# A change to a kernel

A Trainium2 kernel in raw Bass. Each change is traced through the code before it is run; then its result is given, and at the end why.

## The inputs

From the reference program:

~~~python
D_MODEL = 1024
BATCH = 1
SEQ = 2048
DEPTH = 1
DEC_BATCH = 8
DEC_SEQ = 4
PAST_LEN = 16384
PAGE_SIZE = 128
W_A = D_MODEL // 2
HGRN_EXPAND = 128
H_A = W_A // HGRN_EXPAND
DK = HGRN_EXPAND
DV = W_A // H_A
CHUNK = 32
W_B = D_MODEL // 2
POOL_WINDOWS = (2, 4, 8, 16)
N_POOL_GROUPS = len(POOL_WINDOWS)
G_B = W_B // N_POOL_GROUPS
POOL_BUF = max(POOL_WINDOWS) - 1
D_IN = 4 * W_A + 2 * W_B + 2 * D_MODEL
EPS = 1e-6
kernel_name = 'hgrn2_pool_gated_hybrid_step'
_drawn_inputs = setup_inputs
def setup_inputs(seed: int = 0) -> dict:
    key = jax.random.key(seed)
    ks = jax.random.split(key, 14)
    nrm = lambda k, s: jax.random.normal(k, s, jnp.float32)
    return {
        'x_prompt': nrm(ks[0], (BATCH, SEQ, D_MODEL)),
        'x_sample': nrm(ks[1], (DEC_BATCH, DEC_SEQ, D_MODEL)),
        'state_hgrn': 0.5 * nrm(ks[2], (DEPTH, DEC_BATCH, H_A, DK, DV)),
        'state_pool': nrm(ks[3], (DEPTH, DEC_BATCH, POOL_BUF, W_B)),
        'norm_g': 1.0 + 0.02 * nrm(ks[4], (DEPTH, D_MODEL)),
        'w_in': nrm(ks[5], (DEPTH, D_MODEL, D_IN)) * D_MODEL ** -0.5,
        'lb_logits': 0.1 * nrm(ks[6], (DEPTH + 1, W_A)),
        'hgrn_norm_g': 1.0 + 0.02 * nrm(ks[7], (DEPTH, DV)),
        'w_proj_a': nrm(ks[8], (DEPTH, W_A, D_MODEL)) * W_A ** -0.5,
        'w_pool': nrm(ks[9], (DEPTH, N_POOL_GROUPS, G_B, G_B)) * G_B ** -0.5,
        'pool_scale': 1.0 + 0.1 * nrm(ks[10], (DEPTH, W_B)),
        'w_proj_b': nrm(ks[11], (DEPTH, W_B, D_MODEL)) * W_B ** -0.5,
        'w_out': nrm(ks[12], (DEPTH, D_MODEL, D_MODEL)) * D_MODEL ** -0.5,
        'final_norm_g': 1.0 + 0.02 * nrm(ks[13], (D_MODEL,)),
    }
def setup_inputs(seed=0):
    import zlib
    import numpy as np
    out = dict(_drawn_inputs(seed))
    spreads = {}
    factors = {}
    for name, (base, spread) in spreads.items():
        noise = np.random.default_rng([zlib.crc32(name.encode()), seed]).standard_normal(out[name].shape)
        drawn = base * np.exp(spread * noise) if base else spread * noise
        out[name] = __import__('jax').numpy.asarray(drawn.astype(out[name].dtype))
    for name, factor in factors.items():
        out[name] = (out[name] * factor).astype(out[name].dtype)
    return out
~~~

## The kernel

This version passes the check below. Parts that the changes do not touch are left out, as marked.

~~~python
from contextlib import ExitStack
import numpy as np
import concourse.bass as bass
from concourse import mybir
F32 = mybir.dt.float32
F32R = mybir.dt.float32r
U32 = mybir.dt.uint32
ALU = mybir.AluOpType
ACT = mybir.ActivationFunctionType
P = 128
D = 1024
KD = D // P
SEQ = 2048
NB, NT = 8, 4
SAMPLE = NB * NT
T = 416
TILES = (SEQ + SAMPLE) // T
H = 4
G = 4
CHUNK = 32
NG = 3
PT = T - SAMPLE
BUF = 15
WINDOWS = (2, 4, 8, 16)
EPS = 1e-6
QSCALE = float(P) ** -0.5
RAW = 2
RING = 4
AHEAD = RING - 1
UNITS = [(kind, h) for h in range(H) for kind in "fqig"]
# ... lines 31 to 36 left out
NU = len(UNITS)
SLOT = {u: s for s, u in enumerate(UNITS)}
ACCS = []
for _kind, _i in UNITS:
    ACCS += [("ya", _i), ("yb", _i)] if _kind == "y" else [(_kind, _i)]
NA = len(ACCS)
ACC = {a: n for n, a in enumerate(ACCS)}
NZ = 4
LAST_ACC = [ACC[("yb", i)] if kind == "y" else ACC[(kind, i)] for kind, i in UNITS]
MIX_SLOT = {22: 0, 23: 1, 25: 2, 26: 3}
XSQ_SLOT = {28 + 2 * k: k for k in range(KD)}
XNORM = 46
H_SLOT = {47 + k: k for k in range(KD)}
# ... lines 50 to 63 left out
C_NG, C_GN, C_PS, C_FG, C_LB = 0, 8, 9, 13, 21
C_N = 29
Y_ORDER = [k for _, k in sorted([(4 * h + 13, h) for h in range(H)]
                                + [(s + 0.5, 4 + g) for s, g in MIX_SLOT.items()])]
MASKS = 18
ZEROED = 7
LN_EXP = "natural_log_exp_and_others"
LB_STEPS = 8
PE_WARM = (28, 14)
POOL_OUT = 3
RC_FIRST = G + 1
YNORM = 4
def step_kernel(nc, xT, w_all, consts, w_pool, s_in, buf_in, yT, sp_out, pp_out, ss_out, ps_out):
    with ExitStack() as ctx:
        start = (int(nc.sbuf_base) + 63) // 64 * 64
        top = [start]
        def put(name, shape, dt=F32, at=None, parts=P):
            size = 4 * int(np.prod(shape))
            if at is None:
                at = top[0]
                top[0] += (size + 31) // 32 * 32
            return nc.alloc_sbuf_tensor_at(name, [parts, *shape], dt, offset=at)
        def region(size):
            at = top[0]
            top[0] += (size + 31) // 32 * 32
            return at
        B = 4 * T
# ... lines 91 to 103 left out
        hg = [r1 + i * B for i in range(16)] + [r2 + i * B for i in range(8)] + [own, own + B]
# ... lines 105 to 107 left out
        sf = [buf["sf0"], buf["sf1"]]
        qf = [buf["qf0"], buf["qf1"]]
        kin = [buf["kin0"], buf["kin1"]]
# ... lines 111 to 139 left out
                                                               ("y", r3 + 6 * B))}
        xrs = xsq[0]
        xr_at = region(KD * B)
        xres = put("xres", [KD, T], F32, xr_at)
        s0 = [put(f"s0_{i}", [NB, P], F32, at) for i, at in enumerate((r3 + 4 * 4 * P, xr_at))]
        snew = [put(f"snew{i}", [NB, P], F32, at) for i, at in enumerate((r3 + 4 * B, xr_at + 4 * NB * P))]
        ktm = put("ktm", [4, P])
        vtm = put("vtm", [4, P])
        vms = [put(f"vms{i}", [4, P]) for i in range(2)]
        kj2 = put("kj2", [NG, 2, CHUNK])
        kj3 = put("kj3", [NG, 3, CHUNK])
        kj4 = put("kj4", [NG, 4, CHUNK])
        q4 = [put(f"q4_{i}", [NG, 4, CHUNK]) for i in range(2)]
        dprev = put("dprev", [NG, 4])
        dfirst = put("dfirst", [NG, 4])
        dq = put("dq", [NG, 4])
        dg = put("dg", [NG])
        at_sb = put("at_sb", [T])
        ats = put("ats", [SAMPLE])
        carry = put("carry", [H, P])
        EXT = BUF + T
        ext = put("ext", [G, EXT])
        exts = put("exts", [G, NB, BUF + NT])
        pas = put("pas", [NB, BUF + NT])
        pbs = put("pbs", [NB, BUF + NT])
# ... lines 165 to 172 left out
        ones_r = put("ones_r", [P], F32R)
# ... lines 174 to 180 left out
        Z = [ctx.enter_context(nc.psum_tensor(f"Z{i}", [P, 512], F32)) for i in range(NZ)]
        B4, B5, B6, B7 = [ctx.enter_context(nc.psum_tensor(f"B{i}", [P, 512], F32)) for i in range(4, 8)]
        def sem(name):
            return ctx.enter_context(nc.semaphore(name))
# ... lines 185 to 190 left out
        acc_done, tv_done, tk_done, sc_done = sem("acc_done"), sem("tv_done"), sem("tk_done"), sem("sc_done")
        p_done, o_done, ssq_done, mix_done = sem("p_done"), sem("o_done"), sem("ssq_done"), sem("mix_done")
        xssq_done, yssq_done = sem("xssq_done"), sem("yssq_done")
        whi_made, sq_made, sg_made, sb_made = sem("whi_made"), sem("sq_made"), sem("sg_made"), sem("sb_made")
        logf_made, exp_made, osq_made, rst_made = sem("logf_made"), sem("exp_made"), sem("osq_made"), sem("rst_made")
        xsq_made, xrs_made, hhi_made = sem("xsq_made"), sem("xrs_made"), sem("hhi_made")
        yhi_made, mhi_made, ysq_made, yrs_made = sem("yhi_made"), sem("mhi_made"), sem("ysq_made"), sem("yrs_made")
        yln_made, lbe_made = sem("yln_made"), sem("lbe_made")
        wlo_made, kin_made, b_made, d_made = sem("wlo_made"), sem("kin_made"), sem("b_made"), sem("d_made")
        q_made, s_made, s0_copied, og_made = sem("q_made"), sem("s_made"), sem("s0_copied"), sem("og_made")
        t1_made, ylo_made, rc_used, pooled_made = sem("t1_made"), sem("ylo_made"), sem("rc_used"), sem("pooled_made")
        hist_kept, ybm_made, mul_made, mlo_made = sem("hist_kept"), sem("ybm_made"), sem("mul_made"), sem("mlo_made")
        h32_made, hlo_made, y_made, vms_made = sem("h32_made"), sem("hlo_made"), sem("y_made"), sem("vms_made")
        lb_made, zeroed, ptmp_made = sem("lb_made"), sem("zeroed"), sem("ptmp_made")
        x0_summed, gained = sem("x0_summed"), sem("gained")
        kj_made, dq_made, ktm_made = sem("kj_made"), sem("dq_made"), sem("ktm_made")
        ssplit, xsplit, ysplit = sem("ssplit"), sem("xsplit"), sem("ysplit")
        ssplit_hi, xsplit_hi, ysplit_hi = sem("ssplit_hi"), sem("xsplit_hi"), sem("ysplit_hi")
        k_made, win_made, merged = sem("k_made"), sem("win_made"), sem("merged")
        xacc_made, yacc_made, masks = sem("xacc_made"), sem("yacc_made"), sem("masks")
        y_made_pool = sem("y_made_pool")
        z_read = [sem(f"z_read{i}") for i in range(NZ)]
        b4_read, b5_read = sem("b4_read"), sem("b5_read")
        def first(t):
            return isinstance(t, int) and t == 0
        def nth(t, per, i):
            return t * per + (i + 1)
        def acc_ready(t, kind, i):
            return nth(t, NA, ACC[(kind, i)])
        def z_bank(kind, i):
            return Z[ACC[(kind, i)] % NZ]
        def z_sem(kind, i):
            return z_read[ACC[(kind, i)] % NZ]
        def z_done(t, kind, i):
            return nth(t, NA // NZ, ACC[(kind, i)] // NZ)
        def b4_done(t, use, h):
            return nth(t, len(B4_USES), B4_USES.index((use, h))) + 1
        def b5_done(t, use, h):
            return nth(t, len(B5_USES), B5_USES.index((use, h)))
        def landed(t, n):
            return 16 * (t * (NU // RAW) + n // RAW + 1)
        def s_value(t, last, h, i):
            return t * 4 * H + h * (NG + NB if last else 4) + i + 1
        def p_value(t, last, h, i):
            return t * H + h * (3 if last else 1) + i + 1
        def win_value(t, last, g, level, sample=False):
            before = sum(range(1, g + 1)) * (2 if last else 1)
            return t * 10 + before + (2 * level + sample if last else level) + 1
        def pooled_value(t, last, g):
            return t * G + g + 1
        block = ctx.enter_context(nc.Block())
        @block.sync
        def _(sp):
# ... lines 244 to 251 left out
            def tile(t, last):
                for s in range(NU):
                    n = s + RAW
                    if n < NU or not last:
                        sp.wait_ge(wlo_made, nth(t, NU, s))
                        sp.dma_start(wraw[n % RAW][:], w_all[n % NU]).then_inc(w_landed[n % RAW], 16)
                    if s == 29 and not last:
                        sp.wait_ge(ylo_made, nth(t, 8, 7))
                        sp.dma_start(xin[:], xT[t + 1]).then_inc(xin_landed, 16)
                    if s == 11 and not first(t):
                        y_store(t - 1)
                    if s == 6 and last:
                        sp.wait_ge(ysplit, t)
                        sp.dma_start(s0[0][:], s_in[0]).then_inc(s0_landed[0], 16)
                    if s == 14 and last:
                        sp.wait_ge(y_stored, 16 * (TILES - 1))
                        sp.dma_start(s0[1][:], s_in[1]).then_inc(s0_landed[1], 16)
                    if last and s in (15, 19, 23, 27):
                        h = (s - 15) // 4
                        sp.wait_ge(s_made, s_value(t, last, h, NG + NB - 1))
                        sp.dma_start(ss_out[h], snew[min(h, 1)][:]).then_inc(snew_stored, 16)
                        if h < 2:
                            sp.wait_ge(o_done, nth(t, H, h))
                            sp.dma_start(s0[h][:], s_in[h + 2]).then_inc(s0_landed[h], 16)
                    if s == 32:
                        if last:
                            sp.wait_ge(snew_stored, 16 * H)
                        else:
                            sp.wait_ge(y_stored, t * 16)
                        sp.dma_start(xres[:], xT[t]).then_inc(xres_landed, 16)
                if last:
                    sp.dma_start(sp_out, carry[:]).then_inc(ends_stored, 16)
                    sp.wait_ge(ybm_made, nth(t, G, G - 1))
                    sp.dma_start(pp_out, ext[:, :, PT:PT + BUF]).then_inc(ends_stored, 16)
                    sp.dma_start(ps_out, exts[:, :, :, NT:NT + BUF]).then_inc(ends_stored, 16)
                    parts = [(POOL_OUT, POOL_OUT + 2), (0, 2), (POOL_OUT + 2, KD - 1), (KD - 1, KD), (2, POOL_OUT)]
                    for lo, hi in parts:
                        if hi <= POOL_OUT:
                            sp.wait_ge(y_made_pool, hi)
                        else:
                            sp.wait_ge(y_made, t * KD + hi - POOL_OUT)
                        sp.dma_start(yT[t, :, lo:hi, :], xres[:, lo:hi, :]).then_inc(y_stored, 16)
                    sp.wait_ge(ends_stored, 48)
                    sp.wait_ge(snew_stored, 16 * H)
                    sp.wait_ge(y_stored, 16 * (TILES - 1 + len(parts)))
            def y_store(t):
                sp.wait_ge(y_made, nth(t, KD, KD - 1))
                sp.dma_start(yT[t], xres[:]).then_inc(y_stored, 16)
            tile(0, False)
            with sp.Fori(1, TILES - 1) as t:
                tile(t, False)
            tile(TILES - 1, True)
        @block.tensor
        def _(pe):
            def three(out, parts, k_rhs, first, final):
                (wh, wl), (xh, xl) = parts, k_rhs
                pe.matmul(out, wh, xh, start=first, stop=False)
                pe.matmul(out, wh, xl, start=False, stop=False)
                return pe.matmul(out, wl, xh, start=False, stop=final)
            def small(t, last, s):
                for h in range(H):
                    base = 4 * h
                    if s == base + 12:
                        pe.wait_ge(ssplit, nth(t, H, h))
                        pe.wait_ge(b4_read, b4_done(t, "ssq", h) - 1)
                        sum_squares(B4, "head").then_inc(ssq_done, 1)
                    if s == base + 6:
                        pe.wait_ge(z_sem("i", h), z_done(t, "i", h))
                        pe.wait_ge(b5_read, b5_done(t, "tv", h) - 1)
                        transposes(B5, vt, tv_done, vt)
                    if s == base + 7:
                        pe.wait_ge(kj_made, nth(t, 6 * H, 6 * h + 5))
                        if not h:
                            pe.wait_ge(ybm_made, t * G)
                        elif last:
                            pe.wait_ge(s_made, s_value(t, last, h - 1, NG + 3))
                        else:
                            pe.wait_ge(ktm_made, nth(t, H, h - 1))
                        transposes(B7, kj4[:].rearrange("p g j n -> p (g j n)"), tk_done, e4)
                        pe.wait_ge(q_made, nth(t, 3 * H, 3 * h + 1))
                        pe.wait_ge(k_made, nth(t, 2 * H, 2 * h + 1))
                        pe.wait_ge(b4_read, b4_done(t, "scores", h) - 1)
                        for g in range(NG):
                            c = slice(g * P, (g + 1) * P)
# ... lines 336 to 338 left out
                                     kj3[:, g].rearrange("p j n -> p (j n)"))[j]
                                c = slice(g * P + j * CHUNK, g * P + (j + 1) * CHUNK)
                                pe.matmul(B4[0:j * CHUNK, c], k, q2[h % 2][:, c], start=True, stop=True)
                        pe.matmul(B4[0:SAMPLE, PT:T], e2[:, PT:T], e1[:, PT:T], start=True,
                                  stop=True).then_inc(sc_done, 1)
                    if s == base + 8:
                        pe.wait_ge(ktm_made, nth(t, H, h))
                        pe.wait_ge(b5_read, b5_done(t, "tv", h))
                        if h:
                            pe.wait_ge(s_made, s_value(t, last, h - 1, NG + NB - 1 if last else 3))
                        else:
                            pe.wait_ge(ybm_made, t * G)
                        for g in range(NG):
                            mm = pe.matmul(B6[:, g * P:(g + 1) * P], ktm[:, g, :], vtm[:, g, :], start=True, stop=True)
                        if not last:
                            mm = pe.matmul(B6[:, 3 * P:4 * P], ktm[0:CHUNK, 3, :], vtm[0:CHUNK, 3, :], start=True,
                                           stop=True)
                        mm.then_inc(p_done, 1)
                        if last:
                            pe.wait_ge(vms_made, 2 * h + 1)
# ... lines 359 to 361 left out
                    if s == base + 9 and last:
                        pe.wait_ge(s_made, s_value(t, last, h, NG - 1))
                        pe.wait_ge(vms_made, 2 * h + 2)
                        sample_products(B6, vms[1])
                if s in MIX_SLOT:
                    g = MIX_SLOT[s]
                    pe.wait_ge(pooled_made, pooled_value(t, last, g))
                    if g == 1:
                        pe.wait_ge(ktm_made, nth(t, H, H - 1))
                    if g < 2:
                        pe.wait_ge(s_made, s_value(t, last, H - 1, NG + NB - 1 if last else 3))
                    else:
                        pe.wait_ge(ybm_made, nth(t, G, g - 2))
                    pe.matmul((B6, B7)[g % 2][:, 0:T], wpl[:, g, :], pooled[g % 2][:], start=True,
                              stop=True).then_inc(mix_done, 1)
                if s == XNORM and not last:
                    pe.wait_ge(b4_read, b4_done(t, "xssq", 0) - 1)
                    pe.wait_ge(xsplit, t + 1)
                    sum_squares(B4, "x").then_inc(xssq_done, 1)
                if s == YNORM and not first(t):
                    y_squares(t - 1, False)
            def transposes(bank, src, done, rest):
                for g in range(NG):
                    pe.transpose(bank[:, g * P:(g + 1) * P], src[:, g * P:(g + 1) * P], ident[:])
                pe.transpose(bank[0:SAMPLE, 3 * P:4 * P], rest[:, PT:T], ident[:]).then_inc(done, 1)
            def sample_products(bank, v):
                pe.matmul(bank[:], ktm[0:SAMPLE, 3, :], v[0:SAMPLE], start=True, stop=True).then_inc(p_done, 1)
            def y_squares(t, last):
                pe.wait_ge(ysplit, t + 1)
                pe.wait_ge(b5_read, b5_done(t, "yssq", 0) - 1)
                mm = sum_squares(B5, "y", not last)
                if last:
                    pe.wait_ge(ysq_made, nth(t, KD, KD - 1))
                    mm = pe.matmul(B5[:, 0:T], ones_r[:].bitcast(F32), ysq[(KD - 1) % 2][:], start=False, stop=True)
                mm.then_inc(yssq_done, 1)
            def sum_squares(bank, what, final=True):
                pe.matmul(bank[:, 0:T], ones_r[:], sqh[:], start=True, stop=False)
                return pe.matmul(bank[:, 0:T], ones_r[:], sql[what][:], start=False, stop=final)
            def outputs(t, last, h):
                pe.wait_ge(b4_read, b4_done(t, "scores", h))
                pe.wait_ge(b5_read, b5_done(t, "o", h) - 1)
                for g in range(3):
                    c = slice(g * P, (g + 1) * P)
                    pe.matmul(B5[:, c], vtm[:, g, :], at_sb[:, c], start=(g == 0), stop=False,
                              skip_group_check=True)
                a3 = ats[0:SAMPLE, :] if last else at_sb[0:SAMPLE, PT:T]
                pe.matmul(B5[:, PT:T], vtm[0:SAMPLE, 3, :], a3, start=False, stop=False,
                          skip_group_check=True)
                pe.wait_ge(s_made, s_value(t, last, h, NG - 1))
                pe.wait_ge(s0_copied, nth(t, H, h))
                pe.wait_ge(q_made, nth(t, 3 * H, 3 * h + 2))
                for g in range(NG):
                    pe.matmul(B5[:, g * P:(g + 1) * P], s_all[:, g, :],
                              q4[h % 2][:, g].rearrange("p j n -> p (j n)"), start=False, stop=False,
                              skip_group_check=True)
                if not last:
                    mm = pe.matmul(B5[:, PT:T], s_all[:, 3, :], q2[h % 2][:, PT:T], start=False, stop=True,
                                   skip_group_check=True)
                if last:
                    pe.wait_ge(s0_landed[h % 2], 16 * (h // 2 + 1))
                    for b in range(NB):
                        c = PT + b * NT
                        mm = pe.matmul(B5[:, c:c + NT], s0[h % 2][:, b, :], q2[h % 2][:, c:c + NT],
                                       start=False, stop=(b == NB - 1), skip_group_check=True)
                mm.then_inc(o_done, 1)
            def product(t, s, acc, blocks):
                opened(t, acc)
                out = Z[ACC[acc] % NZ][:, 0:T]
                for i, (k, hi, lo, ready, value) in enumerate(blocks):
                    if ready is not None:
                        pe.wait_ge(ready, value)
                    mm = part(s, out, k, hi, lo, i == 0, i == len(blocks) - 1)
                mm.then_inc(acc_done, 1)
            def opened(t, acc):
                n = ACC[acc]
                pe.wait_ge(z_read[n % NZ], t * (NA // NZ) + n // NZ)
            def part(s, out, k, hi, lo, first, final):
                c = slice(k * P, (k + 1) * P)
                return three(out, (whi[s % RING][:, c], wlo[s % RING][:, c]), (hi[:], lo[:]), first, final)
            def tile(t, last):
                for s, (kind, i) in enumerate(UNITS):
                    small(t, last, s)
                    if first(t) and s < 2:
                        if s == 0:
                            first_units()
                        continue
                    pe.wait_ge(wlo_made, nth(t, NU, s))
                    if kind == "y":
                        def ready(k):
                            return (ylo_made, nth(t, 8, Y_ORDER.index(k))) if i == 0 else (None, None)
                        product(t, s, ("ya", i), [(k, yhi[k], ylo[k], *ready(k)) for k in range(4)])
                        product(t, s, ("yb", i), [(k, yhi[k], ylo[k], *ready(k)) for k in range(4, 8)])
                    elif kind == "out" and i < 2:
                        if i == 0:
                            pe.wait_ge(wlo_made, nth(t, NU, s + 1))
                            for u in range(2):
                                opened(t, ("out", u))
                                for k in range(KD - 1):
                                    if u == 0:
                                        pe.wait_ge(mlo_made, nth(t, KD, k))
                                    part(s + u, Z[ACC[("out", u)] % NZ][:, 0:T], k, mhi[k], mlo[k], k == 0, False)
                            pe.wait_ge(mlo_made, nth(t, KD, KD - 1))
                            for u in range(2):
                                part(s + u, Z[ACC[("out", u)] % NZ][:, 0:T], KD - 1, mhi[KD - 1], mlo[KD - 1], False,
                                     True).then_inc(acc_done, 1)
                    elif kind == "out":
                        product(t, s, (kind, i), [(k, mhi[k], mlo[k], None, None) for k in range(KD)])
                    else:
                        product(t, s, (kind, i), [
                            (k, hhi[k], hlo[k], *((hlo_made, nth(t, KD, k)) if s == 0 else (None, None)))
                            for k in range(KD)])
                if last:
                    y_squares(t, True)
            def warm(n):
                for _ in range(n):
                    pe.matmul(B7[:, 0:3 * P], ones_r[:], ones_r[:].unsqueeze(1).broadcast_to([P, 3, P]), start=True,
                              stop=True)
            def first_units():
                for u in range(2):
                    pe.wait_ge(wlo_made, u + 1)
                    for k in range(KD):
                        if u == 0:
                            pe.wait_ge(hhi_made, k + 1)
                        c = slice(k * P, (k + 1) * P)
                        pe.matmul(Z[u][:, 0:T], whi[u][:, c], hhi[k][:], start=(k == 0), stop=False)
                        pe.matmul(Z[u][:, 0:T], wlo[u][:, c], hhi[k][:], start=False, stop=False)
                for k in range(KD):
                    pe.wait_ge(hlo_made, k + 1)
                    for u in range(2):
                        mm = pe.matmul(Z[u][:, 0:T], whi[u][:, k * P:(k + 1) * P], hlo[k][:], start=False,
                                       stop=(k == KD - 1))
                        if k == KD - 1:
                            mm.then_inc(acc_done, 1)
            pe.wait_ge(zeroed, ZEROED)
            warm(PE_WARM[0])
            for i in range(2):
                pe.wait_ge(x0_summed, KD - 3 + i)
                mm = pe.matmul(B4[:, 0:T], ones_r[:].bitcast(F32), h0[i][:], start=(i == 0), stop=(i == 1))
            mm.then_inc(xssq_done, 1)
            warm(PE_WARM[1])
            pe.wait_ge(masks, MASKS)
            pe.wait_ge(wpl_landed, 16)
            tile(0, False)
            with pe.Fori(1, TILES - 1) as t:
                tile(t, False)
            tile(TILES - 1, True)
        @block.scalar
        def _(act):
            def split(t, s_or_n):
                n = s_or_n
                act.wait_ge(w_landed[n % RAW], landed(t, n))
                act.activation(whi[n % RING][:], wraw[n % RAW][:], ACT.Copy).then_inc(whi_made, 1)
            def x_square(t, k):
                if k == 0:
                    act.wait_ge(xin_landed, 16 * t + 16)
                if k >= 3:
                    act.wait_ge(xacc_made, nth(t, KD - 1, k - 3))
                act.activation(xacc[:] if k == 0 else xsq[k % 2][:], xin[:, k, :],
                               ACT.Square).then_inc(xsq_made, 1)
            def x_norm(value):
                act.wait_ge(xssq_done, value)
                act.activation(xrs[:], B4[:, 0:T], ACT.Ln, bias=eps_t[:], scale=1.0 / D).then_inc(b4_read, 1)
            def x_norm_exp(value, b4_value):
                act.wait_ge(b4_read, b4_value)
                act.activation(xrs[:], xrs[:], ACT.Exp, scale=-0.5).then_inc(xrs_made, 1)
            def h_hi(value, k, src=None):
                act.wait_ge(h32_made, (value - 1) * KD + k + 1)
                act.activation(hhi[k][:], (src or h32[k % 2])[:], ACT.Copy).then_inc(hhi_made, 1)
            def sigmoid(t, kind, i, out, done):
                act.wait_ge(acc_done, acc_ready(t, kind, i))
                act.activation(out[:], z_bank(kind, i)[:, 0:T], ACT.Sigmoid).then_inc(done, 1)
# ... lines 533 to 543 left out
            def head_norm(t, h):
                act.wait_ge(ssq_done, nth(t, H, h))
                act.activation(rst[:], B4[:, 0:T], ACT.Ln, bias=eps_t[:], scale=1.0 / P).then_inc(b4_read, 1)
                act.wait_ge(b4_read, b4_done(t, "ssq", h))
                act.activation(rst[:], rst[:], ACT.Exp, scale=-0.5).then_inc(rst_made, 1)
            def tile(t, last):
                for s in range(NU):
# ... lines 551 to 555 left out
                    for h in range(H):
# ... lines 557 to 560 left out
                        if s == 4 * h + 3:
                            act.wait_ge(acc_done, acc_ready(t, "i", h))
                            act.activation(vt[:], z_bank("i", h)[:, 0:T], ACT.Copy).then_inc(z_sem("i", h), 1)
                        if s == 4 * h + 4:
                            sigmoid(t, "g", h, ga[h % 3], sg_made)
                        if s == 4 * h + 6:
                            act.wait_ge(tv_done, nth(t, H, h))
                            act.activation(vtm[:, 0:3, :], B5[:, 0:3 * P].rearrange("p (g v) -> p g v", v=P), ACT.Copy)
                            act.activation(vtm[0:SAMPLE, 3, :], B5[0:SAMPLE, 3 * P:4 * P],
                                           ACT.Copy).then_inc(b5_read, 1)
                        if s == 4 * h + 9:
                            act.wait_ge(o_done, nth(t, H, h))
                            act.activation(osq[:], B5[:, 0:T], ACT.Square).then_inc(osq_made, 1)
                            act.activation(o_sb[:], B5[:, 0:T], ACT.Copy).then_inc(b5_read, 1)
                        if s == 4 * h + 13:
                            act.wait_ge(og_made, nth(t, H, h))
                            act.activation(yhi[h][:], og[h % 2][:], ACT.Copy).then_inc(yhi_made, 1)
                    if s % 4 == 0 and 4 <= s <= 24:
                        act.preload_act_table_set(LN_EXP)
# ... lines 580 to 585 left out
                    for g in range(G):
                        if s == 17 + 2 * g:
# ... lines 588 to 590 left out
                            if last:
                                act.activation(ext[:, g, BUF:BUF + PT], z[:, 0:PT], ACT.Copy)
                                act.activation(exts[:, g, :, BUF:BUF + NT],
                                               z[:, PT:T].rearrange("p (b n) -> p b n", n=NT),
                                               ACT.Copy).then_inc(z_sem("u", g), 1)
                            else:
                                act.activation(ext[:, g, BUF:EXT], z[:, 0:T], ACT.Copy).then_inc(z_sem("u", g), 1)
                        if s == 18 + 2 * g:
                            if g == 3:
                                act.wait_ge(ylo_made, nth(t, 8, Y_ORDER.index(4)))
                            sigmoid(t, "b", g, bg[g % 3], sb_made)
                    if s in MIX_SLOT:
# ... lines 603 to 627 left out
            def y_norm(t):
                act.wait_ge(yssq_done, t + 1)
                act.activation(yrs[:], B5[:, 0:T], ACT.Ln, bias=eps_t[:], scale=1.0 / D).then_inc(b5_read, 1)
                act.wait_ge(b5_read, b5_done(t, "yssq", 0))
                act.activation(yrs[:], yrs[:], ACT.Exp, scale=-0.5).then_inc(yrs_made, 1)
            def y_square(t, j):
                act.wait_ge(z_sem("out", j), z_done(t, "out", j))
                if j >= 3:
                    act.wait_ge(yacc_made, nth(t, KD - 1, j - 3))
                act.activation(yacc[:] if j == 0 else ysq[j % 2][:], xres[:, j, :], ACT.Square).then_inc(ysq_made, 1)
# ... lines 638 to 660 left out
        def _(dve):
            def split(t, n):
                dve.wait_ge(whi_made, nth(t, NU, n))
                dve.tensor_tensor(wlo[n % RING][:], wraw[n % RAW][:], whi[n % RING][:].bitcast(F32),
                                  ALU.subtract).then_inc(wlo_made, 1)
# ... lines 666 to 678 left out
            def gated(t, kind, i, out, made, scalar):
                dve.wait_ge(made, nth(t, 4, i))
                dve.scalar_tensor_tensor(out=out[:], in0=z_bank(kind, i)[:, 0:T], scalar=scalar, in1=out[:],
                                         op0=ALU.mult, op1=ALU.mult).then_inc(z_sem(kind, i), 1)
            def sums(t, last, h):
                dve.wait_ge(logf_made, nth(t, H, h))
                parts = [(0, PT, CHUNK, smask[:, 0:PT]), (PT, T, NT, smask_s[:])] if last else [(0, T, CHUNK, smask[:])]
                for lo, hi, n, mask in parts:
                    ins = dve.tensor_tensor_scan(bc[:, lo:hi], mask, logf[:, lo:hi], 0.0, ALU.mult, ALU.add)
                ins.then_inc(b_made, 1)
                dve.wait_ge(b_made, nth(t, H, h))
                for out, at, sign in ((dd, 0, 1), (dl, 1, -1)):
                    for lo, hi, n, _ in parts:
                        v = bc[:, lo:hi].rearrange("p (c n) -> p c n", n=n)
                        m = n // 2 if at == 0 else n - 1
                        r = v[:, :, m:m + 1].broadcast_to([P, (hi - lo) // n, n])
                        o = out[:, lo:hi].rearrange("p (c n) -> p c n", n=n)
                        a, b = (v, r) if sign == 1 else (r, v)
                        ins = dve.tensor_tensor(o, a, b, ALU.subtract)
                    ins.then_inc(d_made, 1)
# ... lines 699 to 716 left out
            def chunk_decay(h):
                return e3[h % 2][:, 0:PT].rearrange("p (g j n) -> p g j n", g=NG, n=CHUNK)[:, :, :, CHUNK - 1]
            def scores(t, last, h):
                dve.wait_ge(sc_done, nth(t, H, h))
                dve.wait_ge(o_done, t * H + h)
                if h == 0:
                    dve.wait_ge(s_made, t * H * 4)
                dve.tensor_copy(s_all[:, 0, :], carry[:, h, :]).then_inc(s0_copied, 1)
                dve.copy_predicated(at_sb[:, 0:PT], cmask[:].bitcast(U32).rearrange("p a b -> p (a b)"),
                                    B4[:, 0:PT])
                out3, mask3 = (ats[0:SAMPLE, :], cmask_s[0:SAMPLE]) if last else (
                    at_sb[0:SAMPLE, PT:T], cmask[0:SAMPLE, 0:1, 0:SAMPLE])
                dve.copy_predicated(out3, mask3.bitcast(U32).rearrange("p a b -> p (a b)"),
                                    B4[0:SAMPLE, PT:T]).then_inc(b4_read, 1)
            def decayed_keys(t, h):
                dve.wait_ge(k_made, nth(t, 2 * H, 2 * h + 1))
                k2 = e4[:, 0:PT].rearrange("p (g j n) -> p g j n", g=NG, n=CHUNK)
                src = k2[:, :, 0:1, :]
                for j, out in ((1, kj2), (2, kj3), (3, kj4)):
                    d = chunk_decay(h)[:, :, j:j + 1]
                    if j > 1:
                        dve.wait_ge(kj_made, nth(t, 6 * H, 6 * h + 2 * j - 3))
                    dve.tensor_tensor(out[:, :, 0:j, :].rearrange("p g j n -> p g (j n)"),
                                      src.rearrange("p g j n -> p g (j n)"),
                                      d.broadcast_to([P, NG, j * CHUNK]), ALU.mult).then_inc(kj_made, 1)
                    dve.tensor_copy(out[:, :, j, :], k2[:, :, j, :]).then_inc(kj_made, 1)
                    src = out[:]
# ... lines 744 to 753 left out
            def updates(t, last, h):
                for g in range(NG if last else NG + 1):
                    update(t, last, h, g)
                if last:
                    for b in range(4):
                        sample_update(t, h, b)
# ... lines 760 to 792 left out
            def merge(t, j):
                for acc, gate, out, n in (("ya", gA, mA, 0), ("yb", gB, mB, 1)):
                    dve.wait_ge(acc_done, acc_ready(t, acc, j))
                    dve.wait_ge(z_sem("m" + acc[1], j), z_done(t, "m" + acc[1], j))
                    dve.tensor_tensor(out[j % 2][:], z_bank(acc, j)[:, 0:T], gate[j % 3][:],
                                      ALU.mult).then_inc(z_sem(acc, j), 1)
            def merged_rest(t, j):
                dve.wait_ge(mhi_made, nth(t, KD, j))
                dve.tensor_tensor(mlo[j][:], mA[j % 2][:], mhi[j][:].bitcast(F32), ALU.subtract).then_inc(mlo_made, 1)
            def residual(t, j):
                if j == 0:
                    dve.wait_ge(xres_landed, 16 * t + 16)
                dve.wait_ge(acc_done, acc_ready(t, "out", j))
                dve.tensor_tensor(xres[:, j, :], z_bank("out", j)[:, 0:T], xres[:, j, :],
                                  ALU.add).then_inc(z_sem("out", j), 1)
            def tile(t, last):
                for s in range(NU):
# ... lines 810 to 832 left out
                    for h in range(H):
# ... lines 834 to 837 left out
                        if s == 4 * h + 2:
                            gated(t, "q", h, qf[h % 2], sq_made, QSCALE)
                        if s == 4 * h + 4:
                            gated(t, "g", h, ga[h % 3], sg_made, cst[:, C_GN:C_GN + 1])
                            if h and not last:
                                updates(t, last, h - 1)
                            sums(t, last, h)
                            if h and last:
                                updates(t, last, h - 1)
                            queries(t, h)
                        if s == 4 * h + 5:
                            decayed_keys(t, h)
                        if s == 4 * h + 7:
                            scores(t, last, h)
                            dve.wait_ge(tk_done, nth(t, H, h))
                            dve.tensor_copy(ktm[:, 0:3, :], B7[:, 0:3 * P].rearrange("p (g v) -> p g v", v=P))
                            dve.tensor_copy(ktm[0:SAMPLE, 3, :], B7[0:SAMPLE, 3 * P:4 * P]).then_inc(ktm_made, 1)
                        if s == 4 * h + 6:
                            if last:
                                dve.wait_ge(b5_read, b5_done(t, "tv", h))
                                for half in range(2):
                                    dve.tensor_tensor(
                                        vms[half][0:SAMPLE], vtm[0:SAMPLE, 3:4, :].broadcast_to([SAMPLE, 4, P]),
# ... lines 861 to 867 left out
                        if s == 4 * h + 13:
                            dve.wait_ge(yhi_made, nth(t, 8, Y_ORDER.index(h)))
                            dve.tensor_tensor(ylo[h][:], og[h % 2][:], yhi[h][:].bitcast(F32),
                                              ALU.subtract).then_inc(ylo_made, 1)
                    if s % 4 == 0 and 12 <= s <= 24:
                        h = s // 4 - 3
                        dve.wait_ge(b5_read, b5_done(t, "o", h))
                        dve.wait_ge(rst_made, nth(t, H, h))
                        dve.tensor_tensor(og[h % 2][:], o_sb[:], rst[:], ALU.mult).then_inc(t1_made, 1)
# ... lines 877 to 912 left out
            def y_split(t, last):
                dve.wait_ge(yacc_made, nth(t, KD - 1, KD - 3 if last else KD - 2))
                if last:
                    dve.wait_ge(ssq_done, nth(t, H, H - 1))
                else:
                    dve.wait_ge(xssq_done, t + 2)
                split_squares(yacc, "y", (ysplit_hi, ysplit), t + 1)
            def split_squares(src, what, made, value):
                dve.tensor_copy(sqh[:], src[:]).then_inc(made[0], 1)
                dve.wait_ge(made[0], value)
                dve.tensor_tensor(sql[what][:], src[:], sqh[:].bitcast(F32), ALU.subtract).then_inc(made[1], 1)
            def output(t, blocks):
                dve.wait_ge(yrs_made, t + 1)
                for j in blocks:
                    dve.scalar_tensor_tensor(out=xres[:, j, :], in0=xres[:, j, :],
                                             scalar=cst[:, C_FG + j:C_FG + j + 1], in1=yrs[:], op0=ALU.mult,
                                             op1=ALU.mult).then_inc(y_made, 1)
# ... lines 930 to 980 left out
            def step(ins):
                ins.then_inc(masks, 1)
                count[0] += 1
                pool.wait_ge(masks, count[0])
            def x_sum(t, k):
                pool.wait_ge(xsq_made, (t + 1) * KD + k + 1)
                if k > 1:
                    pool.wait_ge(xacc_made, nth(t, KD - 1, k - 2))
                pool.tensor_tensor(xacc[:], xacc[:], xsq[k % 2][:], ALU.add).then_inc(xacc_made, 1)
            def y_sum(t, j):
                pool.wait_ge(ysq_made, nth(t, KD, j))
                if j > 1:
                    pool.wait_ge(yacc_made, nth(t, KD - 1, j - 2))
                pool.tensor_tensor(yacc[:], yacc[:], ysq[j % 2][:], ALU.add).then_inc(yacc_made, 1)
            def wins(level):
                return lambda lo, hi: (pa, pb)[level % 2][:, lo:hi]
# ... lines 997 to 1023 left out
            def tile(t, last):
                for s in range(NU):
                    if s == 0 and not first(t):
                        y_sum(t - 1, KD - 1)
                    for h in range(H):
                        if s == 4 * h + 4:
                            pool.wait_ge(kin_made, nth(t, H, h))
                            pool.wait_ge(exp_made, nth(t, 4 * H, 4 * h + 2))
                            pool.tensor_tensor(e2[:], kin[h % 2][:], e2[:], ALU.mult).then_inc(k_made, 1)
                            pool.wait_ge(exp_made, nth(t, 4 * H, 4 * h + 3))
                            pool.tensor_tensor(e4[:], kin[h % 2][:], e4[:], ALU.mult).then_inc(k_made, 1)
                    for g in range(G):
                        if s == 17 + 2 * g:
                            windows(t, last, g)
                    kind, j = UNITS[s - 1] if s else (None, 0)
                    if kind == "y":
                        pool.wait_ge(z_sem("yb", j), z_done(t, "yb", j))
                        pool.wait_ge(z_sem("ya", j), z_done(t, "ya", j))
                        pool.tensor_tensor(mA[j % 2][:], mA[j % 2][:], mB[j % 2][:], ALU.add).then_inc(merged, 1)
                    if s in XSQ_SLOT and not last and XSQ_SLOT[s]:
                        x_sum(t, XSQ_SLOT[s])
                    if kind == "out" and j:
                        y_sum(t, j)
                if last:
                    pool.wait_ge(gained, POOL_OUT)
                    pool.wait_ge(yrs_made, t + 1)
                    for j in range(POOL_OUT):
                        pool.tensor_tensor(xres[:, j, :], xres[:, j, :], yrs[:], ALU.mult).then_inc(y_made_pool, 1)
# ... lines 1052 to 1077 left out
def column_block(w, c):
    k = w.shape[0] // P
    return w[:, c:c + P].reshape(k, P, P).transpose(1, 0, 2).reshape(P, k * P)
def kernel(x_prompt, x_sample, state_hgrn, state_pool, norm_g, w_in, lb_logits, hgrn_norm_g, w_proj_a, w_pool,
# ... lines 1082 to 1090 left out
    first = {"q": 0, "f": width, "i": 2 * width, "g": 3 * width, "u": 4 * width, "b": 5 * width,
             "ma": 6 * width, "mb": 6 * width + D}
# ... lines 1093 to 1110 left out
    args = [nc.dram_tensor(n, v.shape, mybir.dt.from_np(v.dtype), kind="ExternalInput").ap()
            for n, v in arrays.items()]
    args += [nc.dram_tensor(n, v, F32, kind="ExternalOutput").ap() for n, v in outs.items()]
# ... lines 1114 to 1125 left out
~~~

## The check

Each version is built for the chip and then run in the instruction-level simulator with its race detector on. The run must end, and the outputs must be finite and agree with the reference within bounds. A version can fail by a data race, a semaphore race, a deadlock, NaN or inf, wrong values, a read of memory that it has not written, or a refusal by the build. The simulator fills memory that was never written with NaN and refuses most reads of bytes that still belong to an earlier tile.

## Change 1, to the kernel above

~~~diff
--- before.py
+++ after.py
@@ -69,7 +69,6 @@
 ZEROED = 7
 LN_EXP = "natural_log_exp_and_others"
 LB_STEPS = 8
-PE_WARM = (28, 14)
 POOL_OUT = 3
 RC_FIRST = G + 1
 YNORM = 4
@@ -143,8 +142,11 @@
         xres = put("xres", [KD, T], F32, xr_at)
         s0 = [put(f"s0_{i}", [NB, P], F32, at) for i, at in enumerate((r3 + 4 * 4 * P, xr_at))]
         snew = [put(f"snew{i}", [NB, P], F32, at) for i, at in enumerate((r3 + 4 * B, xr_at + 4 * NB * P))]
-        ktm = put("ktm", [4, P])
-        vtm = put("vtm", [4, P])
+        tm_at = [region(4 * 4 * P) for _ in range(2)]
+        ktm, vtm = put("ktm", [4, P], F32, tm_at[0]), put("vtm", [4, P], F32, tm_at[1])
+        ktm_hi, vtm_hi = put("ktm_hi", [NG, P], F32R, tm_at[0]), put("vtm_hi", [NG, P], F32R, tm_at[1])
+        ktm_lo = put("ktm_lo", [NG, P], F32R, hg[names.index("d")])
+        vtm_lo = [put(f"vtm_lo{i}", [NG, P], F32R, hg[names.index(f"sf{i}")]) for i in range(2)]
         vms = [put(f"vms{i}", [4, P]) for i in range(2)]
         kj2 = put("kj2", [NG, 2, CHUNK])
         kj3 = put("kj3", [NG, 3, CHUNK])
@@ -154,7 +156,10 @@
         dfirst = put("dfirst", [NG, 4])
         dq = put("dq", [NG, 4])
         dg = put("dg", [NG])
-        at_sb = put("at_sb", [T])
+        at_at = region(B)
+        at_sb = put("at_sb", [T], F32, at_at)
+        at_lo = put("at_lo", [PT], F32R, at_at)
+        at_hi = [put(f"at_hi{i}", [PT], F32R, hg[names.index(f"kin{i}")]) for i in range(2)]
         ats = put("ats", [SAMPLE])
         carry = put("carry", [H, P])
         EXT = BUF + T
@@ -195,7 +200,7 @@
         logf_made, exp_made, osq_made, rst_made = sem("logf_made"), sem("exp_made"), sem("osq_made"), sem("rst_made")
         xsq_made, xrs_made, hhi_made = sem("xsq_made"), sem("xrs_made"), sem("hhi_made")
         yhi_made, mhi_made, ysq_made, yrs_made = sem("yhi_made"), sem("mhi_made"), sem("ysq_made"), sem("yrs_made")
-        yln_made, lbe_made = sem("yln_made"), sem("lbe_made")
+        ath_made, lbe_made = sem("ath_made"), sem("lbe_made")
         wlo_made, kin_made, b_made, d_made = sem("wlo_made"), sem("kin_made"), sem("b_made"), sem("d_made")
         q_made, s_made, s0_copied, og_made = sem("q_made"), sem("s_made"), sem("s0_copied"), sem("og_made")
         t1_made, ylo_made, rc_used, pooled_made = sem("t1_made"), sem("ylo_made"), sem("rc_used"), sem("pooled_made")
@@ -204,6 +209,7 @@
         lb_made, zeroed, ptmp_made = sem("lb_made"), sem("zeroed"), sem("ptmp_made")
         x0_summed, gained = sem("x0_summed"), sem("gained")
         kj_made, dq_made, ktm_made = sem("kj_made"), sem("dq_made"), sem("ktm_made")
+        ktl_made, vtl_made, atl_made = sem("ktl_made"), sem("vtl_made"), sem("atl_made")
         ssplit, xsplit, ysplit = sem("ssplit"), sem("xsplit"), sem("ysplit")
         ssplit_hi, xsplit_hi, ysplit_hi = sem("ssplit_hi"), sem("xsplit_hi"), sem("ysplit_hi")
         k_made, win_made, merged = sem("k_made"), sem("win_made"), sem("merged")
@@ -303,11 +309,11 @@
             tile(TILES - 1, True)
         @block.tensor
         def _(pe):
-            def three(out, parts, k_rhs, first, final):
+            def three(out, parts, k_rhs, first, final, **check):
                 (wh, wl), (xh, xl) = parts, k_rhs
-                pe.matmul(out, wh, xh, start=first, stop=False)
-                pe.matmul(out, wh, xl, start=False, stop=False)
-                return pe.matmul(out, wl, xh, start=False, stop=final)
+                pe.matmul(out, wh, xh, start=first, stop=False, **check)
+                pe.matmul(out, wh, xl, start=False, stop=False, **check)
+                return pe.matmul(out, wl, xh, start=False, stop=final, **check)
             def small(t, last, s):
                 for h in range(H):
                     base = 4 * h
@@ -326,7 +332,7 @@
                         elif last:
                             pe.wait_ge(s_made, s_value(t, last, h - 1, NG + 3))
                         else:
-                            pe.wait_ge(ktm_made, nth(t, H, h - 1))
+                            pe.wait_ge(ktl_made, nth(t, H, h - 1))
                         transposes(B7, kj4[:].rearrange("p g j n -> p (g j n)"), tk_done, e4)
                         pe.wait_ge(q_made, nth(t, 3 * H, 3 * h + 1))
                         pe.wait_ge(k_made, nth(t, 2 * H, 2 * h + 1))
@@ -342,14 +348,15 @@
                         pe.matmul(B4[0:SAMPLE, PT:T], e2[:, PT:T], e1[:, PT:T], start=True,
                                   stop=True).then_inc(sc_done, 1)
                     if s == base + 8:
-                        pe.wait_ge(ktm_made, nth(t, H, h))
-                        pe.wait_ge(b5_read, b5_done(t, "tv", h))
+                        pe.wait_ge(ktl_made, nth(t, H, h))
+                        pe.wait_ge(vtl_made, nth(t, H, h))
                         if h:
                             pe.wait_ge(s_made, s_value(t, last, h - 1, NG + NB - 1 if last else 3))
                         else:
                             pe.wait_ge(ybm_made, t * G)
                         for g in range(NG):
-                            mm = pe.matmul(B6[:, g * P:(g + 1) * P], ktm[:, g, :], vtm[:, g, :], start=True, stop=True)
+                            mm = three(B6[:, g * P:(g + 1) * P], (ktm_hi[:, g, :], ktm_lo[:, g, :]),
+                                       (vtm_hi[:, g, :], vtm_lo[h % 2][:, g, :]), True, True)
                         if not last:
                             mm = pe.matmul(B6[:, 3 * P:4 * P], ktm[0:CHUNK, 3, :], vtm[0:CHUNK, 3, :], start=True,
                                            stop=True)
@@ -367,7 +374,7 @@
                     g = MIX_SLOT[s]
                     pe.wait_ge(pooled_made, pooled_value(t, last, g))
                     if g == 1:
-                        pe.wait_ge(ktm_made, nth(t, H, H - 1))
+                        pe.wait_ge(ktl_made, nth(t, H, H - 1))
                     if g < 2:
                         pe.wait_ge(s_made, s_value(t, last, H - 1, NG + NB - 1 if last else 3))
                     else:
@@ -398,12 +405,12 @@
                 pe.matmul(bank[:, 0:T], ones_r[:], sqh[:], start=True, stop=False)
                 return pe.matmul(bank[:, 0:T], ones_r[:], sql[what][:], start=False, stop=final)
             def outputs(t, last, h):
-                pe.wait_ge(b4_read, b4_done(t, "scores", h))
+                pe.wait_ge(atl_made, nth(t, H, h))
                 pe.wait_ge(b5_read, b5_done(t, "o", h) - 1)
-                for g in range(3):
+                for g in range(NG):
                     c = slice(g * P, (g + 1) * P)
-                    pe.matmul(B5[:, c], vtm[:, g, :], at_sb[:, c], start=(g == 0), stop=False,
-                              skip_group_check=True)
+                    three(B5[:, c], (vtm_hi[:, g, :], vtm_lo[h % 2][:, g, :]), (at_hi[h % 2][:, c], at_lo[:, c]),
+                          g == 0, False, skip_group_check=True)
                 a3 = ats[0:SAMPLE, :] if last else at_sb[0:SAMPLE, PT:T]
                 pe.matmul(B5[:, PT:T], vtm[0:SAMPLE, 3, :], a3, start=False, stop=False,
                           skip_group_check=True)
@@ -472,10 +479,6 @@
                             for k in range(KD)])
                 if last:
                     y_squares(t, True)
-            def warm(n):
-                for _ in range(n):
-                    pe.matmul(B7[:, 0:3 * P], ones_r[:], ones_r[:].unsqueeze(1).broadcast_to([P, 3, P]), start=True,
-                              stop=True)
             def first_units():
                 for u in range(2):
                     pe.wait_ge(wlo_made, u + 1)
@@ -493,12 +496,10 @@
                         if k == KD - 1:
                             mm.then_inc(acc_done, 1)
             pe.wait_ge(zeroed, ZEROED)
-            warm(PE_WARM[0])
             for i in range(2):
                 pe.wait_ge(x0_summed, KD - 3 + i)
                 mm = pe.matmul(B4[:, 0:T], ones_r[:].bitcast(F32), h0[i][:], start=(i == 0), stop=(i == 1))
             mm.then_inc(xssq_done, 1)
-            warm(PE_WARM[1])
             pe.wait_ge(masks, MASKS)
             pe.wait_ge(wpl_landed, 16)
             tile(0, False)
@@ -565,9 +566,12 @@
                             sigmoid(t, "g", h, ga[h % 3], sg_made)
                         if s == 4 * h + 6:
                             act.wait_ge(tv_done, nth(t, H, h))
-                            act.activation(vtm[:, 0:3, :], B5[:, 0:3 * P].rearrange("p (g v) -> p g v", v=P), ACT.Copy)
+                            act.activation(vtm_hi[:], B5[:, 0:3 * P].rearrange("p (g v) -> p g v", v=P), ACT.Copy)
                             act.activation(vtm[0:SAMPLE, 3, :], B5[0:SAMPLE, 3 * P:4 * P],
                                            ACT.Copy).then_inc(b5_read, 1)
+                        if s == 4 * h + 7:
+                            act.wait_ge(b4_read, b4_done(t, "scores", h))
+                            act.activation(at_hi[h % 2][:], at_sb[:, 0:PT], ACT.Copy).then_inc(ath_made, 1)
                         if s == 4 * h + 9:
                             act.wait_ge(o_done, nth(t, H, h))
                             act.activation(osq[:], B5[:, 0:T], ACT.Square).then_inc(osq_made, 1)
@@ -841,6 +845,8 @@
                             gated(t, "g", h, ga[h % 3], sg_made, cst[:, C_GN:C_GN + 1])
                             if h and not last:
                                 updates(t, last, h - 1)
+                            if h and last:
+                                dve.wait_ge(p_done, p_value(t, last, h - 1, 0))
                             sums(t, last, h)
                             if h and last:
                                 updates(t, last, h - 1)
@@ -848,10 +854,20 @@
                         if s == 4 * h + 5:
                             decayed_keys(t, h)
                         if s == 4 * h + 7:
+                            dve.wait_ge(b5_read, b5_done(t, "tv", h))
+                            dve.tensor_tensor(vtm_lo[h % 2][:], B5[:, 0:PT].rearrange("p (g v) -> p g v", v=P),
+                                              vtm_hi[:].bitcast(F32), ALU.subtract).then_inc(vtl_made, 1)
+                            dve.wait_ge(tk_done, nth(t, H, h))
+                            b7 = B7[:, 0:PT].rearrange("p (g v) -> p g v", v=P)
+                            dve.tensor_copy(ktm_hi[:], b7)
+                            dve.tensor_copy(ktm[0:SAMPLE, 3, :], B7[0:SAMPLE, 3 * P:4 * P]).then_inc(ktm_made, 1)
+                            dve.wait_ge(ktm_made, nth(t, H, h))
+                            dve.tensor_tensor(ktm_lo[:], b7, ktm_hi[:].bitcast(F32), ALU.subtract).then_inc(ktl_made, 1)
                             scores(t, last, h)
-                            dve.wait_ge(tk_done, nth(t, H, h))
-                            dve.tensor_copy(ktm[:, 0:3, :], B7[:, 0:3 * P].rearrange("p (g v) -> p g v", v=P))
-                            dve.tensor_copy(ktm[0:SAMPLE, 3, :], B7[0:SAMPLE, 3 * P:4 * P]).then_inc(ktm_made, 1)
+                        if s == 4 * h + 8:
+                            dve.wait_ge(ath_made, nth(t, H, h))
+                            dve.tensor_tensor(at_lo[:], at_sb[:, 0:PT], at_hi[h % 2][:].bitcast(F32),
+                                              ALU.subtract).then_inc(atl_made, 1)
                         if s == 4 * h + 6:
                             if last:
                                 dve.wait_ge(b5_read, b5_done(t, "tv", h))
~~~

### Trace

**1. The diff, hunk by hunk.**
- `PE_WARM`, `warm` and its two calls go: dummy matmuls into B7.
- `ktm`, `vtm` are placed at `tm_at`. F32R `ktm_hi`, `vtm_hi` lie over their first three blocks. `ktm_lo` lies on the `d` bytes, `vtm_lo[i]` on `sf{i}`.
- `at_lo` lies over `at_sb[:, 0:PT]`, `at_hi[i]` on `kin{i}`.
- Semaphores: `yln_made` becomes `ath_made`; `ktl_made`, `vtl_made`, `atl_made` are added.
- `three` takes `**check`.
- PE: the waits before the B7 transposes and the mix g == 1 use `ktl_made`. Slot 4h+8 waits `ktl_made`, `vtl_made` and writes B6 with `three`.
- `outputs` waits `atl_made` and writes B5 with `three`.
- ACT: slot 4h+6 writes `vtm_hi`; new slot 4h+7 copies `at_sb` to `at_hi`.
- DVE: a `p_done` wait before `sums` in the last tile; slot 4h+7 forms `vtm_lo`, `ktm_hi`, `ktm_lo`, then `scores`; slot 4h+8 forms `at_lo`.

**2. Shapes, space, operands.** PT = 416 − 32 = 384 = NG·P. Each new tensor needs 4·384 = 1536 bytes of a host of B = 1664 bytes. `tm_at` and `at_at` take 2048, 2048 and 1664 bytes as before, so SBUF does not grow. Each new subtract has at most one PSUM input. `three` gets F32R on both sides, the same pairing as in `part`. No printed line uses `yln_made`. `warm` held no waits.

**3. Counts.** Each new semaphore gains 1 per head: values 1..4 in tile 0, 9..12 in tile 2, 17..20 in tile 4, matching `nth(t, H, h)`. Each has a single incrementing engine.

**4. B5 between ACT, DVE and PE.** DVE reads B5 after `dve.wait_ge(b5_read, b5_done(t, "tv", h))`, so ACT's copies, and `vtm_hi`, are behind it. The next PE write of B5 is in `outputs`, after `atl_made`; PE slot 4h+8 also waits `vtl_made`. The `at_lo` subtract sits behind `ath_made`, behind `b4_read` from `scores`, which DVE issues after the `vtm_lo` subtract. The call site of `outputs` is left out (small, lines 359 to 361). For the later `yssq` write of B5, PE has long passed `vtl_made`.

**5. B7 and `ktm_hi`.** The Trainium skill's page "VectorE: DVE Perf Modes" warns that a same-engine read after write needs a semaphore. `dve.wait_ge(ktm_made, ...)` stands before the `ktm_lo` subtract. The last B7 read of DVE slot 4h+7 now increments `ktl_made`, and the waits before the later B7 transposes and the mix g == 1 are on it. In the last tile the writer waits `s_made` of head h−1, whose update needs products that waited `ktl_made`. Are the previous products finished with `ktm_hi`? DVE waits `tk_done`, from a transpose issued after them; the page "PSUM — Partial Sum Buffer" states that matmuls complete in program order.

**6. `ktm_lo` on `dd`.** `sums` writes `dd` at slot 4h+4; `ktm_lo(h−1)` is read by PE at slot 4h+4. In the last tile the new wait uses `p_value(4, True, h−1, 0)` = 16 + 3(h−1) + 1: 17, 20, 23, the first increment of each head, on the last `three` matmul. In other tiles `updates(h−1)` precedes `sums`; `update` is left out. In the other direction, ACT reads `dd` to form `e1`/`e2`; `tk_done` needs `kj_made`, which needs `k_made` 2h+1, which needs `exp_made` 4h+3. That chain puts the reads first.

**7. `vtm_lo` on `sf`, `at_hi` on `kin`.** GpSimd reads `kin[h % 2]` before `k_made`; the scores wait `k_made`, and ACT's `at_hi` write waits `b4_read` of the scores, so that read is done. The next writers of `sf[h % 2]` and `kin[h % 2]` belong to head h+2, near slots 4h+8 and 4h+9. Those lines (decays, tile) are left out. A sigmoid there waits `acc_done` of unit 4h+8, which PE issues after `small(t, last, 4h+8)`. ACT's `o_done` wait at 4h+9 covers the reads in `outputs`; if it comes before that sigmoid, the order holds. These regions `hg` also overlap r1 and r2, whose other tenants are not printed.

**8. Cycle check.** PE 4h+7 gives `tk_done`, then `sc_done`. DVE 4h+7 needs `tk_done`, `sc_done` and `o_done` of h−1. ACT 4h+7 needs `b4_read`. DVE 4h+8 needs `ath_made`. PE 4h+8 needs `ktl_made`, `vtl_made`; `outputs` needs `atl_made`. Does ACT or DVE need unit 4h+8 before these? The `split` positions are left out, but unit 4h+8 is consumed at slot 4h+8 at the earliest. In DVE slot 4h+8 the head loop handles h+1's `4(h+1)+4` block after h's `at_lo`. `b4_done(t, "scores", h)` can be passed only after that value is reached, since B4 uses are serial. No cycle is visible.

**9. `at_lo` over `at_sb`: ordering.** `at_lo` is written after `ath_made`, so ACT has read `at_sb`. The subtract is in place, element for element. The next `scores` waits `o_done ≥ t·H + h`, so PE has read `at_lo`. Columns PT:T are outside `at_lo`.

**10. `at_lo` over `at_sb`: contents.** `scores` fills `at_sb[:, 0:PT]` by `dve.copy_predicated(at_sb[:, 0:PT], cmask..., B4[:, 0:PT])`, which writes only where the mask is set. The masked positions must be zero, and `scores` does not clear them; the setup is left out. Does the overlay keep them zero? Head 0: masked entries 0, `at_hi` = 0, `at_lo` = 0 − 0 = 0. Head 1: set positions are overwritten with new scores, masked ones still hold the 0 from `at_lo`. The mask is the same for every head and tile, so the invariant survives to tile 4, head 3.

**11. `at_lo` over `at_sb`: names.** From head 1 on, the masked bytes were last written as `at_lo` and are read as `at_sb` by ACT and DVE. Is that a read of another tile's bytes? The predicated copy names all of `at_sb[:, 0:PT]` as its output before those reads, so under that name a writer precedes them. Whether the simulator counts the masked elements as rewritten, the Trainium skill does not say. For `vtm` and `ktm`, block 3 starts at byte 1536, past the `_hi` tensors, and every printed read of those names uses block 3.

**12. Accumulation.** B6: each g runs start, add, add before the next start, so a cleared bit meets only finished columns. B5: the only start is the first matmul at g = 0; first writes to g = 1, 2 and PT:T find clear bits and overwrite, and later ones add. The terms hi·hi, hi·lo, lo·hi drop only lo·lo. For B6, `(ktm_hi, ktm_lo)` is stationary and for B5 `(vtm_hi, vtm_lo)`, as in the originals.

**13. Weighing.** No printed line yields a certain fault. The riskiest new access is ACT's read of `at_sb[:, 0:PT]` after `at_lo` covered those bytes; it is closed by `dve.copy_predicated(at_sb[:, 0:PT], ...)` and `act.wait_ge(b4_read, b4_done(t, "scores", h))`. Second comes the reuse of `sf`, `kin` and `d`, ordered through `o_done`, `k_made` and `p_done`. A stale-read refusal or a race in unprinted lines remains possible, but the version is expected to pass.

Verdict before the run: it passes the check (chance of passing: 66 in 100).

### Result

The version read memory that it had not written, or went out of bounds.

~~~text
RuntimeError: Attempt to read data for sbuf tensor at_sb_196 (id: 153) accessed memory that's potentially conflicting with
  - at_lo_197 (line 84, 
~~~

## Trying a fix

The message, cut after "line 84,", says that a read of `at_sb_196` met bytes still held by `at_lo_197`. Change 1 places `at_lo` at `at_at`, over `at_sb[:, 0:PT]`. For one head `scores` fills `at_sb`, ACT reads it, and DVE writes `at_lo` over it. For the next head `copy_predicated` rewrites only the positions that the mask selects; the others keep `at_lo` as last writer, and `at_sb` is then read whole. Step 11 raised this but let the operand's name settle it. The placement is the fault. The masked zeros must stay in bytes that only `at_sb` writes, so `at_lo` needs another host. `kj4` has exactly 1536 bytes, is rewritten whole, and its printed reader ends at `tk_done`. Its next write must wait for the `outputs` that read `at_lo`. The other new overlays show no partial rewrite in printed lines.

~~~diff
--- before.py
+++ after.py
@@ -151,5 +151,6 @@
         kj2 = put("kj2", [NG, 2, CHUNK])
         kj3 = put("kj3", [NG, 3, CHUNK])
-        kj4 = put("kj4", [NG, 4, CHUNK])
+        kj4_at = region(4 * NG * 4 * CHUNK)
+        kj4 = put("kj4", [NG, 4, CHUNK], F32, kj4_at)
         q4 = [put(f"q4_{i}", [NG, 4, CHUNK]) for i in range(2)]
         dprev = put("dprev", [NG, 4])
@@ -157,7 +158,6 @@
         dq = put("dq", [NG, 4])
         dg = put("dg", [NG])
-        at_at = region(B)
-        at_sb = put("at_sb", [T], F32, at_at)
-        at_lo = put("at_lo", [PT], F32R, at_at)
+        at_sb = put("at_sb", [T])
+        at_lo = put("at_lo", [PT], F32R, kj4_at)
         at_hi = [put(f"at_hi{i}", [PT], F32R, hg[names.index(f"kin{i}")]) for i in range(2)]
         ats = put("ats", [SAMPLE])
@@ -734,4 +734,5 @@
                                     B4[0:SAMPLE, PT:T]).then_inc(b4_read, 1)
             def decayed_keys(t, h):
+                dve.wait_ge(o_done, t * H + h)
                 dve.wait_ge(k_made, nth(t, 2 * H, 2 * h + 1))
                 k2 = e4[:, 0:PT].rearrange("p (g j n) -> p g j n", g=NG, n=CHUNK)
~~~

`at_sb` keeps its masked zeros under its own name. `at_lo` is written after `tk_done` and `sc_done` of its head, and `kj4` is rewritten whole only after `o_done` of the previous head. SBUF does not grow. The new wait stands two slots before the same wait in `scores`, after `updates` of the previous head, so a cycle looks unlikely. What remains is a left-out late reader of `kj4` or a second fault in the `sf`, `kin` and `d` overlays. Chance of passing: 77 in 100.

The patched version passed the check.

The pass confirms that the overlay on `at_sb` was the fault. The run included the left-out lines, and nothing in them failed over `kj4`, though they cannot be checked here. The message is cut and does not show which read of `at_sb` was refused; that it was a read of masked elements is inferred from the code. No chip run was made. "must stay in bytes that only `at_sb` writes" is too strong: by the code, clearing `at_sb[:, 0:PT]` after the `o_done` wait and before each predicated copy, with a wait or an explicit drain between the clear and the copy, would also do; that was not run. The patch removes the shared bytes, and by the printed code it changes no value that is computed. The added wait serves the new host: only the writes of `kj4` need it, but placed at the top of `decayed_keys` it also holds back those of `kj2` and `kj3`.

## Why change 1 failed

The rule comes from the check's description: most reads of bytes that still belong to an earlier tile are refused. In the kernel before the change, the bytes of `at_sb` had no second tenant, so elements that the predicated copy skipped stayed its own. By the code only the checker objects: skipped elements get 0 − 0 = 0, given the initial zeros, whose setup is left out, and `ath_made` and `o_done` order the accesses. A chip run: not run.

The trace in hindsight. Step 11 asked the right question and closed it wrongly: "The predicated copy names all of `at_sb[:, 0:PT]` as its output before those reads, so under that name a writer precedes them." It treated naming a range as output as writing it. Step 10 had already said that the copy "writes only where the mask is set" and that the masked entries "still hold the 0 from `at_lo`". Set beside the check's stated refusal of bytes that belong to an earlier tile, that points to a refusal from head 1 on. Step 10's zero argument concerns values, not ownership.

Step 13 called the read "closed by `dve.copy_predicated(at_sb[:, 0:PT], ...)`", which is false. Its "No printed line yields a certain fault" falls too: the overlay and the predicated copy are both printed. It did name a stale-read refusal as possible.

Steps 9 and 10 hold. One harmless slip: step 2 gives every new tensor a host of 1664 bytes, but `ktm_hi` and `vtm_hi` lie in regions of 2048 bytes. The patched version leaves the overlays on `sf`, `kin` and `d` as they were and passes, so no second fault showed there.

To carry over. When a change overlays a new tensor on a buffer that may be refilled only in part, as by `copy_predicated`, check whether every byte later read under the old name is actually rewritten under that name. Elements that the mask does not select are not, and correct leftover values do not satisfy the simulator's ownership check.
